# A change to a kernel

A Trainium2 kernel in raw Bass. Each change is traced through the code before it is run; then its result is given, and at the end why.

## The inputs

From the reference program:

~~~python
D_MODEL = 1024
BATCH = 1
SEQ = 1024
DEPTH = 1
N_MIXERS = 2
N_SB_LAYERS = (DEPTH + N_MIXERS - 1) // N_MIXERS
N_NSA_LAYERS = DEPTH // N_MIXERS
N_HEADS = 16
HEAD_DIM = 64
MIX_WIDTH = N_HEADS * HEAD_DIM
N_KV_HEADS = 4
GROUP = N_HEADS // N_KV_HEADS
SB_IN = 3 * MIX_WIDTH
NSA_IN = MIX_WIDTH + 6 * N_KV_HEADS * HEAD_DIM + 3 * N_HEADS
D_FF = ((8 * D_MODEL + 2) // 3 + 255) // 256 * 256
PLE_DIM = 256
Q_BLOCK = 128
REL_BUCKETS = 32
REL_MAX_DIST = 128
CMP_LEN = 32
CMP_STRIDE = 16
CMP_HIDDEN = 256
SEL_LEN = 64
SEL_TOPK = 16
WINDOW = 512
FORCED_SCORE = 100.0
EPS = 1e-6
_first_inputs = first_inputs
_narrow_inputs = first_inputs
EXPAND = 2
D_INNER = EXPAND * D_MODEL
D_CONV = D_INNER // 2
D_RET = D_INNER - D_CONV
RET_HEADS = 4
RET_QK_DIM = 256
RET_V_DIM = D_RET // RET_HEADS
CONV_WIDTH = 31
CHUNK = 128
ROPE_BASE = 10000.0
NORM_EPS = 1e-6
N_IN = 3 * D_CONV + 2 * RET_HEADS * RET_QK_DIM + 2 * D_RET
_first_inputs_2 = second_inputs
CHUNK_3 = 64
def setup_inputs(seed=0):
    out = dict(first_inputs(seed))
    for name, value in second_inputs(seed + 1).items():
        if name != "x":
            out[name + "_2"] = value
    for name, value in third_inputs(seed + 2).items():
        if name != "x":
            out[name + "_3"] = value
    return out
def setup_inputs(seed=0):
    import zlib
    import numpy as np
    out = dict(_drawn_inputs(seed))
    spreads = {}
    factors = {'conv_b_3': 2.71, 'ple_norm_w_3': 4.004}
    for name, (base, spread) in spreads.items():
        noise = np.random.default_rng([zlib.crc32(name.encode()), seed]).standard_normal(out[name].shape)
        drawn = base * np.exp(spread * noise) if base else spread * noise
        out[name] = __import__('jax').numpy.asarray(drawn.astype(out[name].dtype))
    for name, factor in factors.items():
        out[name] = (out[name] * factor).astype(out[name].dtype)
    return out
~~~

## The kernel

This version passes the check below. Parts that the changes do not touch are left out, as marked.

~~~python
from contextlib import ExitStack
import numpy as np
import concourse.bass as bass
from concourse import mybir
P = 128
D = 1024
KT = D // P
T = 1024
HALF = T // 2
F32 = mybir.dt.float32
F32R = mybir.dt.float32r
ACT = mybir.ActivationFunctionType
ALU = mybir.AluOpType
HEADS, HEAD_DIM = 16, 64
# ... lines 15 to 21 left out
RET_HEADS, RET_DIM = 4, 256
CHUNKS = T // P
TURN = 2.0 * np.pi
# ... lines 25 to 33 left out
SSD_TAPS = 4
# ... lines 35 to 61 left out
def pair_unit(m, th, paired=True):
# ... lines 63 to 67 left out
def attention_order():
# ... lines 69 to 83 left out
    unit_of.update({key: n for n, key in enumerate(start)})
    freed[:2] = FIRST_FREED
    for j, (within, names) in ATTN_FILL.items():
# ... lines 87 to 90 left out
        for key in keys:
            slot = min(int(done * 2 * within / total), 2 * within - 1)
            fills[8 * j + slot // 2, slot % 2].append(key)
# ... lines 94 to 104 left out
TURN_ORDER = [("in", 0)] + [x for i in range(4) for x in ([("in", i + 1)] if i < 3 else []) + [("out", i)]]
TURN_UNIT, TURN_PANEL, TURN_FREED = {}, {}, []
for _key in TURN_ORDER:
# ... lines 108 to 114 stand in the diff
CONV_DONE = [2 * (n + 1) for n in range(KT)]
S5_OUT_AFTER = {n + 8: n for n in range(8)}
DT_TURN, DT_SOFT, DT_DECAY, DEC_SUM = 10, 12, 13, 15
# ... lines 118 to 150 left out
MOD_BATCHES = 12
MOD_PRODUCTS = {2: MOD_BATCHES - 2, 8: MOD_BATCHES - 1}
MOD_SUMS = {2: MOD_BATCHES - 2, 5: MOD_BATCHES - 1}
MOD_ADDS = {6: MOD_BATCHES - 2, 12: MOD_BATCHES - 1}
MOD_LOAD = 4
MATS = ["ones", "ident", "after", "upto"]
NORMS = [("mix", 1), ("ffn", 1), ("ple", 1), ("first_final", 2), ("conv_ln", 1), ("second_final", 2), ("ple3", 1),
         ("last_final", 1)]
NORMS_OF = dict(NORMS)
ADDED_TILES = {"mix": 7, "conv_ln": 6, "ffn": 6, "ple": 6, "first_final": 6, "second_final": 4, "ple3": 6, "last_final": 6}
SUMS_OF = {_name: KT - ADDED_TILES.get(_name, 1) + 1 + (_n == 1) for _name, _n in NORMS}
MEAN_BANK, NORM_BANK = 4, {"conv_ln": 6}
SQUARES0, SUMMED0, ADDED0, ROOT0, INV0, SPLIT0 = {}, {}, {}, {}, {}, {}
for _i, (_name, _n) in enumerate(NORMS):
# ... lines 165 to 172 left out
def split_count(panel, part):
    if panel in SPLIT_TOGETHER:
        return 2 * panel + 2 * part + 1
    if panel - 1 in SPLIT_TOGETHER:
        return 2 * panel + 2 * part
    return 2 * panel + part + 1
# ... lines 179 to 196 left out
def build(nc, ins, out, last=None):
    run = [n for n, *_ in PHASES]
    if last:
        run = run[:run.index(last) + 1]
    n_panels = PANEL0[run[-1]] + TURNS[run[-1]] * PANELS[run[-1]]
    ctx = ExitStack()
    with ctx:
        sems = {}
        def S(name):
            if name not in sems:
                sems[name] = ctx.enter_context(nc.semaphore(name))
            return sems[name]
        def sb(name, shape, dt=F32, stack=ctx):
            return stack.enter_context(nc.sbuf_tensor(name, shape, dt))
        def dram(name, shape):
            return nc.dram_tensor(name, shape, F32, kind="Internal").ap()
        banks = [ctx.enter_context(nc.psum_tensor(f"bank{b}", [P, 512], F32)) for b in range(2)]
# ... lines 214 to 217 left out
        mats = sb("mats", [P, len(MATS), P])
        mod = sb("mod", [P, 24])
        modg = sb("modg", [P, KT])
        eps = sb("eps", [P, 1])
# ... lines 222 to 238 left out
        xl = sb("xl", [P, KT, T], F32R)
        raw = sb("raw", [P, 2, KT, P])
        wh = sb("wh", [P, 2, KT, P], F32R)
        wl = sb("wl", [P, 2, KT, P], F32R)
        M = {name: mats[:, i, :] for i, name in enumerate(MATS)}
        def col(name, i, n=1):
            return cols[:, COLS[name][0] + i:COLS[name][0] + i + n]
        def norm_buffers(stack):
            return dict(sq=sb("sq", [P, 2, T], F32, stack), hn=sb("hn", [P, 4, HALF], F32, stack))
        with ExitStack() as st:
# ... lines 249 to 289 left out
        with ExitStack() as st:
            tabs = sb("tabs", [P, 4, T], F32, st)
            qr = sb("qr", [P, 2, T], F32, st)
            kr = sb("kr", [P, 2, T], F32, st)
            vt = sb("vt", [P, CHUNKS, 2 * P], F32, st)
            ot = sb("ot", [P, 2, T], F32, st)
            rh = sb("rh", [P, 2, T], F32R, st)
            rl = sb("rl", [P, 2, T], F32R, st)
# ... lines 298 to 303 stand in the diff
            cv = sb("cv", [P, KT, T], F32, st)
            yh = sb("yh", [P, 4, T], F32R, st)
# ... lines 306 to 323 left out
        with ExitStack() as st:
# ... lines 325 to 334 left out
            state = sb("state", [P, D], F32, st)
# ... lines 336 to 351 left out
        spills = dram("spills", [3 * KT + 16, P, T])
        y_spill = dram("y_spill", [D, S5_TAU, S5_BLOCKS])
# ... lines 354 to 372 stand in the diff
        def at(i, c, b):
            return Count(None, c, b) if isinstance(i, int) else Count(i, c, b)
# ... lines 375 to 409 left out
        def _(sp):
# ... lines 411 to 433 left out
            else:
# ... lines 435 to 452 left out
                for c in range(CHUNKS):
# ... lines 454 to 457 left out
                    t = slice(c * P, (c + 1) * P)
# ... lines 459 to 472 left out
        def _(pool):
            nc.gpsimd.memset(eps[:, :], EPS).then_inc(S("eps"), 1)
            def split(panel, freed, back, gains=None, halves=range(2)):
                slot = panel.b % 2
                pool.wait_ge(S(f"panel_in{slot}"), panel.half(1) * 16)
                if gains is not None:
                    pool.wait_ge(S("setup"), 32)
                    nc.gpsimd.tensor_tensor(raw[:, slot], raw[:, slot],
                                            col(gains, 0, KT).unsqueeze(2).broadcast_to([P, KT, P]), ALU.mult
# ... lines 482 to 484 left out
                for part in halves:
                    k = slice(part * SLABS, (part + 1) * SLABS)
                    if freed is not None and part == 0:
                        pool.wait_ge(S("unit_half"), freed.value(-back))
                    if freed is not None and part == 1:
                        pool.wait_ge(S("unit_done"), freed.value())
                    nc.gpsimd.tensor_copy(wh[:, slot, k], raw[:, slot, k]).then_inc(S("panel_high"), 1)
                    pool.wait_ge(S("panel_high"), split_count(panel.b, part) if panel.i is None else panel.double(part + 1))
# ... lines 493 to 522 left out
        def _(pe):
# ... lines 524 to 542 left out
            def split_done(panel, part):
                pe.wait_ge(S("panel_split"), split_count(panel.b, part) if panel.i is None else panel.double(part + 1))
# ... lines 545 to 590 left out
                        mm = nc.tensor.transpose(banks[2 + c][:, p * P:(p + 1) * P], pb[:, c, p, :, :], M["ident"])
# ... lines 592 to 602 left out
            def s5_inputs(n):
# ... lines 604 to 607 left out
                for p in range(4):
                    for c in range(2):
                        for par in range(2):
                            rows = slice(par * S5_N, (par + 1) * S5_N)
                            mm = nc.tensor.matmul(banks[4 + c][rows, p * P:(p + 1) * P], w1[:, n % 2, c, p, rows],
                                                  u5[:, 8 * n + 2 * p + par, :], start=True, stop=True,
                                                  skip_group_check=True)
# ... lines 615 to 645 left out
                    mm = nc.tensor.matmul(banks[NORM_BANK.get(name, 2) + th][:, :], M["ones"],
                                          x[:, th * HALF:(th + 1) * HALF], start=k == last_added, stop=k == KT - 1)
                    if th or k == KT - 1:
                        mm.then_inc(S("norm_summed"), 1)
            def norm_sum(name, k):
# ... lines 651 to 657 left out
                ones = M["ones"][:, 0:1]
# ... lines 659 to 665 left out
                for a, (x, weights, to) in enumerate(parts):
                    sums = banks[4][:, to].rearrange("p (n c) -> p n c", c=KT)
                    for c in range(CHUNKS):
                        mm = nc.tensor.matmul(sums[:, :, c], x[:, c * P:(c + 1) * P], weights,
                                              start=k == last_added and c == 0 and a == 0, stop=k == KT - 1,
                                              skip_group_check=True)
                mm.then_inc(S("norm_summed"), 1)
            def norm_spread(name, row, bank, sem):
# ... lines 674 to 697 left out
                    mm = nc.tensor.matmul(banks[6][:, m:m + 1], msum[:, m * P:(m + 1) * P], M["ones"][:, 0:1],
                                          start=m == 0, stop=True, skip_group_check=True)
# ... lines 700 to 736 left out
            def scores(g, c):
                if g >= STEPS or c not in parts(g):
                    return
                j, i, w = g // 8, g % 8, part_width(g, c)
                last_unit = ATTN_UNIT["k", j, 1]
                for th in range(2):
                    evicted(pe, units("attn") + (last_unit - 1 + th))
                for a in range(2):
                    n = parts_before(g, c) + a
                    if n >= 3:
                        pe.wait_ge(S("sig_done"), n - 2)
                    rows = slice(a * HEAD_DIM, (a + 1) * HEAD_DIM)
                    mm = nc.tensor.matmul(banks[2 + n % 3][:, :w], qT[rows, j % 2, i * P:(i + 1) * P],
                                          kT[rows, j % 2, c * HALF:c * HALF + w], start=True, stop=True)
                    mm.then_inc(S("scores_ready"), 1)
            def turn_weights(g, c):
                if c not in parts(g):
                    return
                for a in range(2):
# ... lines 756 to 759 left out
                    for q in range(part_width(g, c) // P):
                        s = c * HALF + q * P
                        mm = nc.tensor.transpose(banks[6 + n % 2][:, q * P:(q + 1) * P], ab[:, g % 2, a, s:s + P],
                                                 M["ident"])
                    mm.then_inc(S("at_full"), 1)
            def values(g):
                j, i = g // 8, g % 8
                if i % 4 == 0 and g:
                    pe.wait_ge(S("ol_ready"), 2 * j + i // 4)
                if i == 0:
                    for u in range(4):
                        evicted(pe, a_unit(("v", j // 2, u)))
                pe.wait_ge(S("at_ready"), parts_before(g + 1))
                t = slice(i % 4 * P, (i % 4 + 1) * P)
                for s in range(i + 1):
                    keys = slice(0, P - 1 if s == i else P)
                    for a in range(2):
                        rows = slice(a * HEAD_DIM, (a + 1) * HEAD_DIM)
                        c0 = j % 2 * P + a * HEAD_DIM
                        mm = nc.tensor.matmul(banks[5][rows, t], vtok[keys, j // 2 % 2, s, c0:c0 + HEAD_DIM],
                                              at_[keys, a, s * P:(s + 1) * P], start=s == 0, stop=s == i,
                                              skip_group_check=True)
                mm.then_inc(S("value_done"), 1)
            first_pair(units("attn"), panels("attn"), "mix")
            scores(0, 0)
            for key in ATTN_START[4:]:
                attn_project(key)
                if key[2] == 1:
                    scores(1, 0)
            for g in range(STEPS):
                turn_weights(g, 0)
                scores(g + 2, 0)
# ... lines 792 to 794 left out
                scores(g + 2, 1)
                values(g)
# ... lines 797 to 867 left out
            def retention(n):
                for m in range(4):
                    tile_x(ret_unit("qk", n) + 2 * m, ret_panel("qk", n) + m)
# ... lines 871 to 908 stand in the diff
                        mm = nc.tensor.matmul(banks[2 + th][:, :], M["ones"], ot[:, m, th * HALF:(th + 1) * HALF],
                                              start=m == 0, stop=m == 1)
                    mm.then_inc(S("ret_sum"), 1)
                if n + 1 < RET_HEADS:
                    ret_v(n + 1, 0)
                else:
                    pe.wait_ge(S("mean_acc"), KT)
                    for th in range(2):
                        nc.tensor.matmul(banks[MEAN_BANK + th][:, :], M["ones"], conv_sum[:, th * HALF:(th + 1) * HALF],
                                         start=True, stop=True).then_inc(S("mean_sum"), 1)
                pe.wait_ge(S("o_square"), n * 2 + 2)
                for th in range(2):
# ... lines 921 to 927 stand in the diff
                out_two(ret_unit("out", n), ret_panel("out", n), rh, rl,
                        "conv_ln" if n == RET_HEADS - 1 else None,
# ... lines 930 to 935 left out
            def hidden_and_out(name, high, low, sem, norm, in_high=xh, in_low=xl, split=None):
                for kind, i in TURN_ORDER:
# ... lines 938 to 944 left out
                    else:
                        pe.wait_ge(S(sem), i * 4 + 4)
                        s = slice(2 * (i % 2), 2 * (i % 2) + 2)
# ... lines 948 to 953 left out
            if "s5_u" in run:
# ... lines 955 to 965 left out
                for th in range(2):
                    bank_free(units("dt") + th)
                    t = slice(th * HALF, (th + 1) * HALF)
# ... lines 969 to 975 left out
                def dt_turn():
                    for th in range(2):
                        evicted(pe, units("dt") + th)
                    for c in range(CHUNKS):
                        mm = nc.tensor.transpose(banks[2][:, c * SSD_HEADS:(c + 1) * SSD_HEADS],
                                                 dt_rows[:, c * P:(c + 1) * P], M["ident"][0:SSD_HEADS, 0:SSD_HEADS])
                    mm.then_inc(S("dt_step"), 1)
                def dec_sum():
                    pe.wait_ge(S("da_ready"), 1)
                    for r, name in enumerate(("upto", "after", "ones")):
                        mm = nc.tensor.matmul(banks[3][:, r * P:(r + 1) * P], M[name],
# ... lines 987 to 1000 left out
            def ssd_turn_x(c):
                pe.wait_ge(S(f"f_in{c % 2}"), (c // 2 + 1) * 16)
                for q in range(8):
                    mm = nc.tensor.transpose(banks[q // 4][:, q % 4 * P:(q % 4 + 1) * P], f[:, c % 2, q, :], M["ident"])
                mm.then_inc(S("x_turned"), 1)
            def ssd_turn_b(c):
                if c:
                    pe.wait_ge(S("state_ready"), c + 1)
                for q in range(SSD_GROUPS):
                    mm = nc.tensor.transpose(banks[6][:, q * P:(q + 1) * P], f[:, c % 2, 8 + q, :], M["ident"])
# ... lines 1011 to 1016 left out
            def ssd_decays(c):
                pe.wait_ge(S("mt_ready"), c + 1)
                for q in range(4):
# ... lines 1020 to 1023 left out
                    nc.tensor.matmul(banks[seg_banks[q]][:, :], M["after"],
                                     mt[:, 4 * q:4 * q + 4, :].rearrange("p h t -> p (h t)"),
                                     start=True, stop=True).then_inc(S("seg_done"), 1)
            def ssd_direct(c):
# ... lines 1028 to 1031 left out
                for q in range(KT):
                    nc.tensor.matmul(banks[2 + q // 4][:, q % 4 * P:(q % 4 + 1) * P], f[:, c % 2, q, :], dd[:, q, :],
                                     start=q % 4 == 0, stop=False, skip_group_check=True)
            def ssd_intra(c):
                pe.wait_ge(S("w_masked"), c + 1)
                for hd in range(SSD_HEADS):
                    mm = nc.tensor.matmul(banks[2 + hd // 8][:, hd % 8 * SSD_P:(hd % 8 + 1) * SSD_P], lt[:, hd, :],
                                          xd[:, hd * SSD_P:(hd + 1) * SSD_P], start=False, stop=True,
                                          skip_group_check=True)
                mm.then_inc(S("intra_done"), 1)
            def ssd_inter(c):
# ... lines 1043 to 1045 left out
                for g in range(SSD_GROUPS):
                    mm = nc.tensor.matmul(banks[4 + g // 2][:, g % 2 * 256:(g % 2 + 1) * 256], f[:, c % 2, 12 + g, :],
                                          state[:, g * 256:(g + 1) * 256], start=True, stop=True)
# ... lines 1049 to 1069 left out
                    mm = nc.tensor.matmul(banks[7][:, :], M["ones"],
                                          sq2[:, :].rearrange("p (g m t) -> p g m t", g=SSD_GROUPS, m=2)[:, :, m, :],
                                          start=m == 0, stop=m == 1)
# ... lines 1073 to 1122 left out
        def _(act):
# ... lines 1124 to 1128 left out
            def side_high(n):
                act.wait_ge(S("side_in"), 16 * n)
                A(ph[:, :, :], pf[:, :, :], ACT.Copy).then_inc(S("ph_ready"), 1)
# ... lines 1132 to 1143 left out
            def norm_root(name):
                if NORMS_OF[name] == 1:
                    load_functions(EXP_AND_LN)
                    for th in range(2):
                        b = banks[NORM_BANK.get(name, 2) + th][:, :]
                        act.wait_ge(S("norm_summed"), SUMMED0[name] + SUMS_OF[name] - 1 + th)
                        A(b, b, ACT.Ln, bias=eps[:, 0:1], scale=1.0 / D).then_inc(S("norm_root"), 1)
                        act.wait_ge(S("norm_root"), ROOT0[name] + th + 1)
                        A(b, b, ACT.Exp, scale=-0.5).then_inc(S("norm_spread"), 1)
# ... lines 1153 to 1161 left out
            def norm_high(name, i, mode="split"):
# ... lines 1163 to 1165 left out
                if mode == "silu":
                    A(x, x, ACT.Silu, bias=col("conv_ln_b_2", k)).then_inc(S("norm_silu"), 1)
# ... lines 1168 to 1178 left out
            def attn_take(key):
# ... lines 1180 to 1189 left out
                else:
# ... lines 1191 to 1193 left out
                    A(vtok[:, i % 2, 2 * u:2 * u + 2, :], banks[u % 2][:, :].rearrange("p (c n) -> p c n", n=2 * P),
                      ACT.Copy).then_inc(S(f"bank_free{u % 2}"), 1)
            act.dma_start(cols[:, :], ins["cols"]).then_inc(S("setup"), 16)
            act.dma_start(mats[:, :, :], ins["mats"]).then_inc(S("setup"), 16)
# ... lines 1198 to 1203 left out
            act.wait_ge(S("eps"), 1)
# ... lines 1205 to 1222 left out
            def take_turned(g, c):
# ... lines 1224 to 1228 left out
                for a in range(2):
                    n = parts_before(g, c) + a
                    act.wait_ge(S("at_full"), n + 1)
                    A(at_[:, a, c * HALF:c * HALF + w], banks[6 + n % 2][:, :w], ACT.Copy).then_inc(S("at_ready"), 1)
# ... lines 1233 to 1239 left out
            A(s5c[:, 8, :], s5c[:, 6, :], ACT.Sin, scale=0.5).then_inc(S("s5_act"), 1)
# ... lines 1241 to 1245 left out
            for g in range(STEPS):
# ... lines 1247 to 1255 left out
                if g % 4 == 3:
# ... lines 1257 to 1260 left out
                    A(oh[:, j % 2, half * HALF:(half + 1) * HALF], banks[5][:, :], ACT.Copy
                      ).then_inc(S("oh_ready"), 1)
            if "ffn_first" in run:
# ... lines 1264 to 1273 left out
                def hidden(unit, gh_before, parity, first=False):
                    for m in range(2):
# ... lines 1276 to 1279 left out
                        for th in range(2):
                            evicted(act, unit + (4 * m + pair_unit(1, th, paired)))
                            A(gh[:, parity, m, th * HALF:(th + 1) * HALF], gt[:, th, :], ACT.Copy
# ... lines 1283 to 1299 left out
            def side_take(name, norm):
                for m in range(2 * KT):
                    th = m % 2
                    produced(act, units(name) + m)
                    A(side[:, m // 2, th * HALF:(th + 1) * HALF], banks[th][:, :], ACT.Copy
# ... lines 1305 to 1336 left out
            def conv_take(n, j, th):
# ... lines 1338 to 1341 left out
                A(sv[:, n % 2, j, th * HALF:(th + 1) * HALF], banks[u.b % 2][:, :], (ACT.Sigmoid, ACT.Copy)[j]
# ... lines 1343 to 1367 left out
            def ret_v(hd, half, unit=None):
                for u in (2 * half, 2 * half + 1) if unit is None else (2 * half + unit,):
                    produced(act, ret_unit("v", hd) + u)
                    A(vt[:, 2 * u:2 * u + 2, :], banks[u % 2][:, :].rearrange("p (c n) -> p c n", n=2 * P), ACT.Copy
# ... lines 1372 to 1375 left out
            def retention(n):
                act.wait_ge(S("rope_done"), n * 8 + 8)
                if n == 0:
                    act.wait_ge(S("gates_stored"), 2 * KT * 16)
# ... lines 1380 to 1399 stand in the diff
                act.wait_ge(S("o_centered"), n * 4 + 4)
                for m in range(2):
                    A(qr[:, m, :], ot[:, m, :], ACT.Square).then_inc(S("o_square"), 1)
                if n + 1 < RET_HEADS:
                    ret_v(n + 1, 0)
# ... lines 1405 to 1413 stand in the diff
                    act.wait_ge(S("conv_stored1"), (KT // 2 - 1) * 16)
                if n == RET_HEADS - 1:
                    cv_load(CONV_LOADS[2])
                for th in range(2):
                    t = slice(th * HALF, (th + 1) * HALF)
                    for m in range(2):
                        act.wait_ge(S("ry_done"), n * 4 + (2 * th + m + 1))
                        A(rh[:, m, t], ot[:, m, t], ACT.Copy).then_inc(S("rh_ready"), 1)
# ... lines 1422 to 1425 left out
                else:
# ... lines 1427 to 1429 left out
                    for k, tile in enumerate(LN_TILES):
# ... lines 1431 to 1438 left out
            if "pw" in run:
# ... lines 1440 to 1443 left out
                def pw_high(i, u):
                    m, th = pair_tile(u, i == 0)
                    evicted(act, turn_unit("pw", "in", i) + u)
                    A(yh[:, 2 * (i % 2) + m, th * HALF:(th + 1) * HALF], yt[:, u % 2, :], ACT.Copy
# ... lines 1448 to 1494 left out
            def ssd_steps(c, part):
# ... lines 1496 to 1498 left out
                for hd in range(8 * part, 8 * part + 8):
                    mm = A(mt[:, hd, :], M["upto"], ACT.Copy, scale=da[:, c, hd:hd + 1])
                if part:
                    mm.then_inc(S("mt_ready"), 1)
            if "s5_u" in run:
                norm_highs("second_final", taken={
                    PAIR_TAKEN[m]: lambda m=m: spill_tile(units("s5_u"), m, 0, m, ACT.Copy, True) for m in range(2)})
                spill_tiles("s5_u", 0, ACT.Copy, True, True)
                act.wait_ge(S("h_kept"), 4 * KT)
                act.dma_start(h_spill[:, :, :], h[:, :, :]).then_inc(S("h_moved"), 16)
                def s5_kernel(n):
# ... lines 1510 to 1512 left out
                    for par in range(2):
                        mm = A(gm[:, :, :].rearrange("p (q a) h -> p a q h", a=2)[:, par],
                               banks[6 + par][:, 0:4 * S5_H].rearrange("p (q h) -> p q h", h=S5_H), ACT.Copy)
# ... lines 1516 to 1524 left out
                    for c in range(2):
                        mm = A(w1[:, n % 2, c], banks[2 + c][:, :].rearrange("p (q n) -> p q n", n=P), ACT.Copy)
                    mm.then_inc(S("w1_ready"), 1)
                def s5_inputs(n):
# ... lines 1529 to 1531 left out
                    for c in range(2):
                        mm = A(s5[:, c, 4 * n:4 * n + 4, :], banks[4 + c][:, :].rearrange("p (q b) -> p q b", b=P),
                               ACT.Copy)
# ... lines 1535 to 1548 left out
                def first_tap(e):
# ... lines 1550 to 1554 left out
                    A(spill[:, e % 2, :], xc[:, e % 2, 0:T], ACT.Identity, bias=col("conv_b_3", e),
                      scale=col("conv_w_3", e * SSD_TAPS)).then_inc(S("x_first"), 1)
                def take_xbc(e):
                    if e >= 2:
                        act.wait_ge(S("xo_ready"), e - 1)
                    for th in range(2):
                        produced(act, xbc_unit(e) + th)
                        A(xc[:, e % 2, SSD_TAPS - 1 + th * HALF:SSD_TAPS - 1 + (th + 1) * HALF], banks[th][:, :],
                          ACT.Copy).then_inc(S(f"bank_free{th}"), 1)
# ... lines 1564 to 1588 left out
                def softplus():
# ... lines 1590 to 1593 left out
                    A(dtmp[:, :, :], dtmp[:, :, :], ACT.Exp, scale=-1.0).then_inc(S("dt_step"), 1)
                    act.wait_ge(S("dt_step"), 4)
                    A(dtmp[:, :, :], dtmp[:, :, :], ACT.Ln, bias=1.0).then_inc(S("dt_step"), 1)
# ... lines 1597 to 1638 left out
            def ssd_take_b(c):
# ... lines 1640 to 1642 left out
                A(bt[:, :], banks[6][:, :], ACT.Copy).then_inc(S("bt_ready"), 1)
# ... lines 1644 to 1648 left out
            def ssd_root(c):
# ... lines 1650 to 1653 left out
                A(banks[7][:, :], banks[7][:, :], ACT.Exp, scale=-0.5).then_inc(S("rs_ready"), 1)
# ... lines 1655 to 1678 left out
            if "glu" in run:
# ... lines 1680 to 1687 left out
                for k in range(KT):
# ... lines 1689 to 1697 left out
                    A(y5h[:, k, :], yg[:, k % 2, :], ACT.Copy).then_inc(S("yg_high"), 1)
# ... lines 1699 to 1736 left out
        def _(dve):
# ... lines 1738 to 1770 left out
            def norm_split(name, gain, mode="split", src=h, taken={}):
                hn, n0 = nb["hn"], SPLIT0[name]
                spread = 2 * INV0[name]
                def scale(i):
# ... lines 1775 to 1833 left out
            link(V.tensor_copy(own_key[:, T - P:T], M["ident"]))
# ... lines 1835 to 2027 left out
            def conv_input(n):
# ... lines 2029 to 2031 left out
                for th in range(2):
                    for j in range(2):
                        evicted(dve, unit + pair_unit(j, th, n == 0))
                    o, t = CONV_TAPS - 1 + th * HALF, slice(th * HALF, (th + 1) * HALF)
# ... lines 2036 to 2039 left out
            def conv_tap(n, k, acc, out):
                for th in range(2):
                    t = slice(th * HALF, (th + 1) * HALF)
# ... lines 2043 to 2057 left out
            def last_taps(many):
                nonlocal taps_done
                last = lambda th: last_acc[:, th * HALF:(th + 1) * HALF]
                for k in range(taps_done, min(taps_done + many, CONV_TAPS)):
                    conv_tap(KT - 1, k, last, last)
                    taps_done = k + 1
                    if taps_done == CONV_TAPS:
                        conv_added(KT - 1, last_acc[:, :])
# ... lines 2066 to 2097 left out
            def retention(n):
                dve.wait_ge(S("tabs_in"), n * 16 + 16)
                for x, dst in enumerate((qr, kr)):
                    u0 = ret_unit("qk", n) + 4 * x
                    cos, sin = tabs[:, 2 * x, :], tabs[:, 2 * x + 1, :]
                    for th in range(2):
                        t = slice(th * HALF, (th + 1) * HALF)
# ... lines 2105 to 2108 left out
                    last_taps(2)
                    for th in range(2):
                        t = slice(th * HALF, (th + 1) * HALF)
# ... lines 2112 to 2116 left out
                        V.tensor_tensor(rt[:, 0, :], sin[:, t], banks[th][:, :], ALU.mult)
                        V.tensor_tensor(rt[:, 1, :], cos[:, t], banks[th][:, :], ALU.mult
                                        ).then_inc(S(f"bank_free{th}"), 1)
                        evicted(dve, u0 + (2 + th))
                        V.tensor_tensor(dst[:, 0, t], dst[:, 0, t], rt[:, 0, :], ALU.subtract
                                        ).then_inc(S("rope_done"), 1)
                        V.tensor_tensor(dst[:, 1, t], dst[:, 1, t], rt[:, 1, :], ALU.add
# ... lines 2124 to 2141 stand in the diff
                                               ).then_inc(S("o_centered"), 1)
                if n == RET_HEADS - 1:
                    for k in range(LN_FIRST):
# ... lines 2145 to 2151 stand in the diff
                                               ALU.mult, ALU.mult).then_inc(S("r_scaled"), 1)
                    for m in range(2):
                        dve.wait_ge(S("r_scaled"), n * 4 + (2 * th + m + 1))
                        V.scalar_tensor_tensor(ot[:, m, t], ot[:, m, t], col("ret_gn_b_2", 2 * n + m), rg[:, m, t],
                                               ALU.add, ALU.mult).then_inc(S("ry_done"), 1)
                for th in range(2):
                    t = slice(th * HALF, (th + 1) * HALF)
                    for m in range(2):
                        dve.wait_ge(S("rh_ready"), n * 4 + (2 * th + m + 1))
                        mm = V.tensor_tensor(rl[:, m, t], ot[:, m, t], rh[:, m, t].bitcast(F32), ALU.subtract)
# ... lines 2162 to 2166 left out
            if "pw" in run:
# ... lines 2168 to 2177 left out
                def pw_low(i, u):
                    m, th = pair_tile(u, i == 0)
                    t, y = slice(th * HALF, (th + 1) * HALF), 2 * (i % 2) + m
# ... lines 2181 to 2207 left out
            if "s5_u" in run:
# ... lines 2209 to 2216 left out
                def powers(n, first):
                    r = []
                    for c in range(2):
                        q = s5p[:, c, first:first + S5_TAU, 4 * n:4 * n + 4]
                        q = q if first else q[:, ::-1]
                        r.append(q.rearrange("p a q -> p q a").unsqueeze(3).broadcast_to([P, 4, S5_TAU, S5_H]))
                    return r
                def over_tau(t):
                    return [x.unsqueeze(2).broadcast_to([P, 4, S5_TAU, S5_H]) for x in t]
                def s5_kernel(n):
                    if n:
                        dve.wait_ge(S("gm_done"), n)
                    q = [s5c[:, c, 4 * n:4 * n + 4].unsqueeze(2).broadcast_to([P, 4, S5_H]) for c in range(2)]
# ... lines 2230 to 2268 left out
                def within_run(j):
                    shape = [P, 2, S5_PAIRS, S5_RUNS]
                    a = [powers_a[:, c, :, 0:1].unsqueeze(1).broadcast_to(shape) for c in range(2)]
# ... lines 2272 to 2413 left out
            if "ssd_out" in run:
# ... lines 2415 to 2418 left out
                V.memset(state[:, :], 0.0).then_inc(S("state_ready"), 1)
                V.tensor_tensor(dd[:, :, :], M["ident"].unsqueeze(1).broadcast_to([P, KT, P]),
                                col("ssd_D_3", 0, KT).unsqueeze(2).broadcast_to([P, KT, P]), ALU.mult
                                ).then_inc(S("dd_ready"), 1)
# ... lines 2423 to 2438 left out
            if "glu" in run:
                dve.wait_ge(S("h_moved"), 32)
                for k in range(KT):
                    for u in (2 * k, 2 * k + 1):
                        m, th = pair_tile(u, k < 2)
                        t = slice(th * HALF, (th + 1) * HALF)
# ... lines 2445 to 2449 left out
                def glu_low(i, m):
                    for th in range(2):
                        t, y = slice(th * HALF, (th + 1) * HALF), 2 * (i % 2) + m
# ... lines 2453 to 2455 left out
                for kind, i in TURN_ORDER:
# ... lines 2457 to 2463 left out
                    for m in range(2):
                        for th in range(2):
                            e, t = 4 * i + 2 * m + th, slice(th * HALF, (th + 1) * HALF)
# ... lines 2467 to 2476 left out
            if "gate3" in run:
                gate_add("gate3", 1, "last_final")
                dve.wait_ge(S("norm_spread"), 2 * INV0["last_final"] + 2)
                for k in range(KT):
                    for th in range(2):
                        t = slice(th * HALF, (th + 1) * HALF)
                        V.scalar_tensor_tensor(h[:, k, t], h[:, k, t], col("final_norm_w_3", k), banks[2 + th][:, :],
                                               ALU.mult, ALU.mult).then_inc(S("h_final"), 1)
def lay_out(a):
# ... lines 2486 to 2491 left out
    def pack(parts):
        s = np.stack(parts)
# ... lines 2494 to 2521 left out
    for kind, hd in RET_ORDER:
        parts = {"qk": (3, 4), "v": (5,), "out": ()}[kind]
        stream += [w2[part * KT + 2 * hd + m] for part in parts for m in range(2)]
# ... lines 2525 to 2531 left out
    wdt = np.zeros((D, 2 * P), np.float32)
# ... lines 2533 to 2541 left out
    stream = np.stack(stream).reshape(len(stream), P, KT * P)
    cols = np.zeros((P, N_COLS), np.float32)
    for name, (c, n) in COLS.items():
        w = np.asarray(a[name])
# ... lines 2546 to 2548 left out
        elif name == "s5_D_3":
            cols[:, c:c + n] = np.tile(w.reshape(S5_GROUPS, S5_H).T, (S5_TAU, 1))
        elif name == "ssd_D_3":
            cols[:, c:c + n] = np.repeat(w.reshape(-1), SSD_P).reshape(n, P).T
        elif name in ("dt_bias_3", "A_log_3"):
            cols[:, c:c + n] = np.broadcast_to(w.reshape(1, n), (P, n))
        else:
            cols[:, c:c + n] = w.reshape(n, P).T
    row, column = np.arange(P)[:, None], np.arange(P)[None, :]
    mats = np.stack([np.ones((P, P)), row == column, row > column, row <= column], 1).astype(np.float32)
    def feature_major(x):
        return np.ascontiguousarray(x.T.reshape(-1, P, x.shape[0]).transpose(1, 0, 2))
    maps = {"wstream": stream, "mod_w": mod_w, "cols": cols, "mats": mats, "x": feature_major(a["x"][0]),
            "p1": feature_major(a["p"][0, 0]), "p3": feature_major(a["p_3"][0, 0])}
    def pairs(x):
        x = x.reshape((S5_PAIRS, 2, S5_N) + x.shape[2:])
        return np.moveaxis(x, 0, 2).reshape((P, S5_PAIRS) + x.shape[3:])
    dt = np.broadcast_to(a["s5_log_dt_3"][0][:, None], (S5_GROUPS, S5_N))
    maps["s5_small"] = np.stack([pairs(a["s5_A_re_3"][0]), pairs(a["s5_A_im_3"][0]), pairs(dt)], 1)
    bc = np.stack([pairs(a["s5_B_re_3"][0]), pairs(a["s5_B_im_3"][0]),
# ... lines 2569 to 2572 left out
def rope_tables():
    half = RET_DIM // 2
    inv = (1.0 / (np.float32(10000.0) ** np.linspace(0.0, 1.0, half, dtype=np.float32))).astype(np.float32)
    theta = (np.arange(T, dtype=np.float32)[None, :] * inv[:, None]).astype(np.float64)
    out = np.zeros((RET_HEADS, P, 4, T), np.float32)
    for hd in range(RET_HEADS):
        g = 1.0 - 2.0 ** (-5.0 - hd)
        t = np.arange(T, dtype=np.float64)
        dq, dk = g ** t, g ** -t * RET_DIM ** -0.5
        for j, (f, d) in enumerate(((np.cos, dq), (np.sin, dq), (np.cos, dk), (np.sin, dk))):
            out[hd, :, j] = f(theta) * d
    return out
def kernel(**inputs):
# ... lines 2586 to 2589 left out
    for name, a in lay_out({k: np.asarray(v) for k, v in inputs.items()}).items():
        a = np.ascontiguousarray(a)
# ... lines 2592 to 2597 left out
    return np.ascontiguousarray(y.transpose(2, 1, 0)).reshape(1, T, D)
~~~

## The check

Each version is built for the chip and then run in the instruction-level simulator with its race detector on. The run must end, and the outputs must be finite and agree with the reference within bounds. A version can fail by a data race, a semaphore race, a deadlock, NaN or inf, wrong values, a read of memory that it has not written, or a refusal by the build. The simulator fills memory that was never written with NaN and refuses most reads of bytes that still belong to an earlier tile. The race detector takes semaphore waits and drains, with what follows from them, as order. Queue order serves between TensorE's matmuls and transposes, except in the row-tile case below; on another engine it does not order a compute instruction's write after an earlier compute instruction's read, whatever the distance. It also counts as data races, when nothing orders them, two engines on one PSUM bank and 32-partition quadrant, reads included; two matmuls from different row tiles of one tiling mode into one bank and quadrant; and two Pool instructions in which different Q7 cores both read or both write the same 16 partitions, the cores being counted from each operand's start partition. A wait on an engine's compute instruction covers its earlier compute instructions. Most reads of SBUF or PSUM bytes last written under another tensor's name are refused, padding included.

## Change 1, to the kernel above

~~~diff
--- before.py
+++ after.py
@@ -108,7 +108,9 @@
     _u = sum({"in": 4, "out": 16}[k] for k, _ in TURN_UNIT)
     TURN_UNIT[_key], TURN_PANEL[_key] = _u, len(TURN_FREED)
     TURN_FREED += [_u + n for n in {"in": [2, 4], "out": [8, 16]}[_key[0]]]
-TAPS_STEP = 4
+RET_SPAN = 256
+RET_SPANS = T // RET_SPAN
+TAPS_IN_SPAN = 2
 CONV_LOADS = [2, 4, 0, 6]
 LN_TILES = [_k + _m for _k in CONV_LOADS for _m in range(2)]
 LN_FIRST = 4
@@ -298,6 +300,7 @@
             pt = sb("pt", [P, 2, HALF], F32, st)
             rt = sb("rt", [P, 2, HALF], F32, st)
             rg = tabs[:, 0:2, :]
+            ktok, ret_state = rt[:, 0, :], rt[:, 1, :]
         with ExitStack() as st:
             cg = sb("cg", [P, 2, T], F32, st)
             pad_3 = sb("pad_norms3", [P, 2 * T], F32, st)
@@ -354,19 +357,6 @@
         h_spill = dram("h_spill", [P, KT, T])
         wstream = ins["wstream"]
         block = ctx.enter_context(nc.Block())
-        ret_steps = [(th, i) for th in range(2) for i in range(4 * th + 4)]
-        ret_col = [max(0, i * P - th * HALF) for th, i in ret_steps]
-        RS = len(ret_steps)
-        ret_diag_no, n_ = [], 0
-        for th, i in ret_steps:
-            n_ += i >= 4 * th
-            ret_diag_no.append(n_ if i >= 4 * th else 0)
-        ret_rest_no, n_ = [], 0
-        for s_, c0 in enumerate(ret_col):
-            rest = not ret_diag_no[s_] or c0 + P < HALF
-            n_ += rest
-            ret_rest_no.append(n_ if rest else 0)
-        ret_rest_no.append(n_)
         seg_banks = [5, 0, 1, 5]
         def settled(eng):
             eng.wait_ge(S("setup"), 32)
@@ -871,38 +861,71 @@
                 evicted(pe, ret_unit("v", n) + 2)
                 evicted(pe, ret_unit("v", n) + 3)
                 pe.wait_ge(S("rope_done"), n * 8 + 6)
-                def probs_ready(s):
-                    if ret_rest_no[s]:
-                        pe.wait_ge(S("p_rest"), n * ret_rest_no[-1] + ret_rest_no[s])
-                    if ret_diag_no[s]:
-                        pe.wait_ge(S("p_diag"), n * 8 + ret_diag_no[s])
-                def scores(s):
-                    th, i = ret_steps[s]
-                    c0 = ret_col[s]
-                    if s >= 2:
-                        probs_ready(s - 2)
-                    if th and not i:
+                def kept(c, part):
+                    return 2 * (n * (RET_SPANS - 1) + c) + part
+                def span(c):
+                    return slice(c * RET_SPAN, (c + 1) * RET_SPAN)
+                def scores(c):
+                    if c == 2:
                         pe.wait_ge(S("rope_done"), n * 8 + 8)
-                    for k in range(2):
-                        mm = nc.tensor.matmul(banks[4 + s % 2][:, c0:], kr[:, k, i * P:(i + 1) * P],
-                                              qr[:, k, th * HALF + c0:(th + 1) * HALF], start=k == 0, stop=k == 1)
+                    o = banks[4 + c % 2]
+                    for j in range(2):
+                        for k in range(2):
+                            mm = nc.tensor.matmul(o[:, 256 * j:256 * j + RET_SPAN - j * P],
+                                                  kr[:, k, (2 * c + j) * P:(2 * c + j + 1) * P],
+                                                  qr[:, k, c * RET_SPAN + j * P:(c + 1) * RET_SPAN],
+                                                  start=k == 0, stop=k == 1, skip_group_check=True)
                     mm.then_inc(S("ret_scores"), 1)
-                def values(s):
-                    th, i = ret_steps[s]
-                    c0 = ret_col[s]
-                    probs_ready(s)
-                    if i == 0 and th:
-                        pe.wait_ge(S("o_ready"), n * 4 + 2)
+                def turn_keys(c):
+                    for j in range(2):
+                        for k in range(2):
+                            mm = nc.tensor.transpose(banks[3][:, (2 * j + k) * P:(2 * j + k + 1) * P],
+                                                     kr[:, k, (2 * c + j) * P:(2 * c + j + 1) * P], M["ident"])
+                    mm.then_inc(S("keys_and_state"), 1)
+                def values(c):
+                    pe.wait_ge(S("p_rest"), n * RET_SPANS + c + 1)
+                    pe.wait_ge(S("p_diag"), n * RET_SPANS + c + 1)
+                    if c >= 2:
+                        pe.wait_ge(S("o_ready"), n * RET_SPANS + c - 1)
+                    o = banks[6 + c % 2]
+                    for j in range(2):
+                        for m in range(2):
+                            mm = nc.tensor.matmul(o[:, m * RET_SPAN + j * P:(m + 1) * RET_SPAN],
+                                                  vt[:, 2 * c + j, m * P:(m + 1) * P],
+                                                  pt[:, c % 2, 256 * j:256 * j + RET_SPAN - j * P],
+                                                  start=j == 0 and m == 0, stop=c == 0 and j == 1,
+                                                  skip_group_check=True)
+                    if c == 0:
+                        mm.then_inc(S("ret_values"), 1)
+                def earlier_values(c):
+                    pe.wait_ge(S("keys_state_kept"), kept(c - 1, 2))
                     for m in range(2):
-                        mm = nc.tensor.matmul(banks[6 + m][:, c0:], vt[:, i, m * P:(m + 1) * P],
-                                              pt[:, s % 2, c0:], start=i == 0, stop=i == 4 * th + 3,
-                                              skip_group_check=True)
+                        for k in range(2):
+                            mm = nc.tensor.matmul(banks[6 + c % 2][:, m * RET_SPAN:(m + 1) * RET_SPAN],
+                                                  ret_state[:, k * RET_DIM + m * P:k * RET_DIM + (m + 1) * P],
+                                                  qr[:, k, span(c)], start=False, stop=k == 1, skip_group_check=True)
                     mm.then_inc(S("ret_values"), 1)
+                def state(c):
+                    pe.wait_ge(S("keys_state_kept"), kept(c, 1))
+                    for j in range(2):
+                        for k in range(2):
+                            mm = nc.tensor.matmul(banks[2][:, k * RET_DIM:(k + 1) * RET_DIM],
+                                                  ktok[:, (2 * j + k) * P:(2 * j + k + 1) * P], vt[:, 2 * c + j, :],
+                                                  start=c == 0 and j == 0 and k == 0, stop=c == RET_SPANS - 2 and j == 1,
+                                                  skip_group_check=True)
+                    mm.then_inc(S("keys_and_state"), 1)
                 scores(0)
-                for s in range(RS):
-                    if s + 1 < RS:
-                        scores(s + 1)
-                    values(s)
+                turn_keys(0)
+                scores(1)
+                for c in range(RET_SPANS):
+                    values(c)
+                    if c:
+                        earlier_values(c)
+                    if c + 1 < RET_SPANS:
+                        state(c)
+                    if c + 2 < RET_SPANS:
+                        turn_keys(c + 1)
+                        scores(c + 2)
                 pe.wait_ge(S("o_ready"), n * 4 + 4)
                 for th in range(2):
                     for m in range(2):
@@ -921,7 +944,7 @@
                     for m in range(2):
                         mm = nc.tensor.matmul(banks[2 + th][:, :], M["ones"], qr[:, m, th * HALF:(th + 1) * HALF],
                                               start=m == 0, stop=m == 1)
-                    mm.then_inc(S("r_summed"), 1)
+                    mm.then_inc(S("ret_sum"), 1)
                 if n + 1 < RET_HEADS:
                     ret_v(n + 1, 1)
                 pe.wait_ge(S("rl_ready"), n * 2 + 1)
@@ -1380,20 +1403,31 @@
                 act.dma_start(rg, gate_spill[1, 2 * n:2 * n + 2].rearrange("k p t -> p k t")).then_inc(S("rg_in"), 16)
                 if n == RET_HEADS - 1:
                     conv_store(KT - 1)
-                for s, (th, j) in enumerate(ret_steps):
-                    if ret_rest_no[s]:
-                        c0 = ret_col[s] + (P if ret_diag_no[s] else 0)
-                        act.wait_ge(S("ret_scores"), n * RS + (s + 1))
-                        if ret_diag_no[s]:
-                            act.wait_ge(S("p_diag"), n * 8 + ret_diag_no[s])
-                        if s >= 2:
-                            act.wait_ge(S("ret_values"), n * RS + (s - 1))
-                        A(pt[:, s % 2, c0:], banks[4 + s % 2][:, c0:], ACT.Copy).then_inc(S("p_rest"), 1)
-                    if j == 4 * th + 3:
-                        act.wait_ge(S("ret_values"), n * RS + (s + 1))
-                        for m in range(2):
-                            A(ot[:, m, th * HALF:(th + 1) * HALF], banks[6 + m][:, :], ACT.Copy
-                              ).then_inc(S("o_ready"), 1)
+                def kept(c, part):
+                    return 2 * (n * (RET_SPANS - 1) + c) + part
+                def rest(c):
+                    act.wait_ge(S("ret_scores"), n * RET_SPANS + c + 1)
+                    if c >= 2:
+                        act.wait_ge(S("ret_values"), n * RET_SPANS + c - 1)
+                    A(pt[:, c % 2, P:RET_SPAN], banks[4 + c % 2][:, P:RET_SPAN], ACT.Copy).then_inc(S("p_rest"), 1)
+                def keep_keys(c):
+                    act.wait_ge(S("keys_and_state"), kept(c, 1))
+                    A(ktok, banks[3][:, :], ACT.Copy).then_inc(S("keys_state_kept"), 1)
+                def keep_state(c):
+                    act.wait_ge(S("keys_and_state"), kept(c, 2))
+                    A(ret_state, banks[2][:, :], ACT.Copy).then_inc(S("keys_state_kept"), 1)
+                rest(0)
+                keep_keys(0)
+                rest(1)
+                for c in range(RET_SPANS):
+                    act.wait_ge(S("ret_values"), n * RET_SPANS + c + 1)
+                    A(ot[:, :, c * RET_SPAN:(c + 1) * RET_SPAN],
+                      banks[6 + c % 2][:, :].rearrange("p (m t) -> p m t", m=2), ACT.Copy).then_inc(S("o_ready"), 1)
+                    if c + 1 < RET_SPANS:
+                        keep_state(c)
+                    if c + 2 < RET_SPANS:
+                        keep_keys(c + 1)
+                        rest(c + 2)
                 if n == RET_HEADS - 1:
                     for k in CONV_LOADS[:2]:
                         cv_load(k)
@@ -1405,9 +1439,9 @@
                 load_functions(EXP_AND_LN)
                 for th in range(2):
                     b = banks[2 + th][:, :]
-                    act.wait_ge(S("r_summed"), n * 2 + th + 1)
-                    A(b, b, ACT.Ln, bias=eps[:, 0:1], scale=1.0 / RET_DIM).then_inc(S("r_log"), 1)
-                    act.wait_ge(S("r_log"), n * 2 + th + 1)
+                    act.wait_ge(S("ret_sum"), n * 4 + th + 3)
+                    A(b, b, ACT.Ln, bias=eps[:, 0:1], scale=1.0 / RET_DIM).then_inc(S("r_spread"), 1)
+                    act.wait_ge(S("r_spread"), n * 4 + 2 * th + 1)
                     A(b, b, ACT.Exp, scale=-0.5).then_inc(S("r_spread"), 1)
                 if n == 0:
                     act.wait_ge(S("conv_stored0"), KT // 2 * 16)
@@ -2124,18 +2158,19 @@
                                         ).then_inc(S("rope_done"), 1)
                     if x == 0:
                         last_taps(2)
-                for s, c0 in enumerate(ret_col):
-                    if s == TAPS_STEP:
-                        last_taps(6)
-                    if ret_diag_no[s]:
-                        dve.wait_ge(S("ret_scores"), n * RS + (s + 1))
-                        if s >= 2:
-                            dve.wait_ge(S("ret_values"), n * RS + (s - 1))
-                        V.tensor_tensor(pt[:, s % 2, c0:c0 + P], banks[4 + s % 2][:, c0:c0 + P], M["upto"], ALU.mult
-                                        ).then_inc(S("p_diag"), 1)
+                for c in range(RET_SPANS):
+                    dve.wait_ge(S("ret_scores"), n * RET_SPANS + c + 1)
+                    if c >= 2:
+                        dve.wait_ge(S("ret_values"), n * RET_SPANS + c - 1)
+                    diag = slice(0, 2 * RET_SPAN)
+                    V.tensor_tensor(pt[:, c % 2, diag].rearrange("p (j t) -> p j t", j=2)[:, :, 0:P],
+                                    banks[4 + c % 2][:, diag].rearrange("p (j t) -> p j t", j=2)[:, :, 0:P],
+                                    M["upto"].unsqueeze(1).broadcast_to([P, 2, P]), ALU.mult).then_inc(S("p_diag"), 1)
+                    if c + 1 < RET_SPANS:
+                        last_taps(TAPS_IN_SPAN)
                 dve.wait_ge(S("o_ready"), n * 4 + 4)
                 for th in range(2):
-                    dve.wait_ge(S("ret_sum"), n * 2 + (th + 1))
+                    dve.wait_ge(S("ret_sum"), n * 4 + (th + 1))
                     for m in range(2):
                         o = ot[:, m, th * HALF:(th + 1) * HALF]
                         V.scalar_tensor_tensor(o, banks[2 + th][:, :], -1.0 / RET_DIM, o, ALU.mult, ALU.add
@@ -2145,7 +2180,7 @@
                         ln_center(k)
                 dve.wait_ge(S("rg_in"), n * 16 + 16)
                 for th in range(2):
-                    dve.wait_ge(S("r_spread"), n * 2 + th + 1)
+                    dve.wait_ge(S("r_spread"), n * 4 + 2 * th + 2)
                     t = slice(th * HALF, (th + 1) * HALF)
                     for m in range(2):
                         V.scalar_tensor_tensor(ot[:, m, t], ot[:, m, t], col("ret_gn_g_2", 2 * n + m), banks[2 + th][:, :],
~~~

### Trace

1. Hunks in order.
- Constants: `TAPS_STEP` goes; `RET_SPAN = 256`, `RET_SPANS = 4`, `TAPS_IN_SPAN = 2` come.
- `ktok, ret_state` become views of `rt[:, 0, :]` and `rt[:, 1, :]`, each [128, 512] fp32.
- The tables `ret_steps`, `ret_col`, `RS`, `ret_diag_no`, `ret_rest_no` go.
- TensorE `retention`: `scores` into `banks[4 + c % 2]`, `turn_keys` into `banks[3]`, `values` and `earlier_values` into `banks[6 + c % 2]`, `state` into `banks[2]`; new semaphores `keys_and_state`, `keys_state_kept`.
- The variance sum increments `ret_sum` instead of `r_summed`.
- ScalarE `retention`: `rest`, `keep_keys`, `keep_state`, and a copy of one span into `ot`.
- ScalarE Ln/Exp: `r_log` is folded into `r_spread`; the wait moves to `ret_sum`.
- VectorE: one masked multiply per span from `banks[4 + c % 2]` into `pt`; `last_taps(2)` three times; new `ret_sum` count.
- VectorE: new `r_spread` count.

2. `scores(c)`, shapes. For c=0: j=0 writes bank 4 columns 0:256 from `kr` tokens 0:128 and `qr` 0:256; j=1 writes columns 256:384 from `kr` 128:256 and `qr` 128:256. Could the `start` at j=1, k=0 spoil group j=0? The Trainium skill, page "PSUM — Partial Sum Buffer", states that such a matmul clears bits over the bank and leaves data. Group j=0 has finished both k by then, so its data stays. The wait `rope_done >= n*8+6` covers the first half of the tokens; c=2 reaches token 512 and waits for `n*8+8`. `turn_keys(2)` reads `kr` 512:768 and is issued after `scores(2)`, hence behind that wait.

3. Readers of the score bank, head 0, span 0. TensorE: `mm.then_inc(S("ret_scores"), 1)` brings `ret_scores` to 1. ScalarE `rest(0)`: `act.wait_ge(S("ret_scores"), 1)`, then `A(pt[:, 0, 128:256], banks[4][:, 128:256], ACT.Copy)`. VectorE, c=0: `dve.wait_ge(S("ret_scores"), 1)`, then `V.tensor_tensor(...)` reading `banks[4]` columns 0:128 and 256:384 on all 128 partitions.

Does anything order these two reads? The removed ScalarE block held `if ret_diag_no[s]: act.wait_ge(S("p_diag"), n * 8 + ret_diag_no[s])` before its copy. The new `rest` has no `p_diag` wait. Earlier ScalarE waits are `rope_done` 8 and `gates_stored`; `rope_done` is incremented by VectorE instructions that precede the masked multiply, so it does not cover it. The VectorE loop waits on `ret_scores` and, for c≥2, `ret_values` before its multiply; it never waits on `p_rest`. Both engines are released by the same increment and read bank 4 on all four quadrants. The check counts two engines on one bank and quadrant as a race, reads included, and the PSUM page above reports a collision for a ScalarE read against a VectorE read even at disjoint columns. This is a data race at n=0, c=0.

4. The same pair on later spans. c=1: both wait `ret_scores >= 2` and read bank 5. c=2: both wait `ret_scores >= 3` and `ret_values >= 1`; the latter follows `p_rest` 1 and `p_diag` 1, which concern span 0 only. c=3 matches with 4 and 2. The race recurs on every span.

5. Reuse of score banks and `pt`. `scores(2)` rewrites bank 4 after `values(0)` waited `p_rest >= 1` and `p_diag >= 1`, so both readers are done. `pt[:, 0]` is rewritten at c=2 behind `ret_values >= 1`. `values` reads `pt` columns 0:256 and 256:384: VectorE writes 0:128 and 256:384, ScalarE 128:256. Every byte read has a writer, and the writers are disjoint.

6. `keys_and_state` counts, n=0. TensorE order: turn_keys(0)=1, state(0)=2, turn_keys(1)=3, state(1)=4, turn_keys(2)=5, state(2)=6. `kept(c, part) = 2c + part` gives 1, 2, 3, 4, 5, 6, and head 1 starts at `2 * 3 = 6`. ScalarE copies in the same order. `turn_keys(1)` rewrites bank 3 after `state(0)` waited `keys_state_kept >= 1`. `keep_keys(1)` rewrites `ktok` behind count 3, which covers `state(0)`. `state(1)` adds into bank 2 after `earlier_values(1)` waited `keys_state_kept >= 2`. `keep_state(1)` rewrites `ret_state` behind count 4, from a matmul issued after `earlier_values(1)`. No wait asks for an increment that depends on itself: `values(0)` needs `rest(0)`, `state(0)` needs `keep_keys(0)`, both early on ScalarE.

7. `rt` shared with the rope code. ScalarE writes `ktok` after `act.wait_ge(S("rope_done"), n * 8 + 8)`, the last VectorE read of `rt`. For head n+1, VectorE rewrites `rt` after its waits on `ret_sum` of head n, whose matmuls follow `earlier_values(3)`. The tensor name is `rt` in both uses. Whether `last_acc` or `conv_tap` use `rt` lies in lines left out.

8. Accumulation in banks 6, 7 and 2. `values`: `start` only at j=0, m=0; m=1 finds its bits clear at columns 256:512 and overwrites; j=1 adds on 128:256 and 384:512; `earlier_values` adds on all 512. `state(0)`: k=0 starts, k=1 overwrites columns 256:512, later matmuls add. No other `start` hits bank 2 before the sums, which follow `o_ready >= n*4+4`. That copy is ScalarE's last in the loop and covers `keep_state(2)` and `keep_keys(2)`. Since `rope_tables` folds `g ** t` and `g ** -t` into q and k, an undecayed sum of key-value products is the right state. Bank 6 is rewritten at c=2 behind `o_ready >= 1`.

9. Banks 2 and 3 at the start of a head. For n≥1, VectorE reads them at `r_scaled` of head n−1, before the rope work that `rope_done >= n*8+6` covers. For n=0 the earlier users of these banks are in lines left out.

10. `ret_sum` and `r_spread`. TensorE now gives four `ret_sum` increments per head: means 1, 2 and variances 3, 4. VectorE waits `n*4 + th + 1`, ScalarE `n*4 + th + 3`. `r_spread` per head: Ln 1, Exp 2, Ln 3, Exp 4; ScalarE waits 1 and 3, VectorE 2 and 4. Each semaphore has one incrementing engine, and the counts match. `o_ready` stays at four per head.

11. Taps and operands. `last_taps(6)` becomes three calls of 2, so the total per head is unchanged at 6. GpSimd touches nothing new; the VectorE multiply has one PSUM input; the PSUM writes are fp32 and within one bank; ScalarE's new copies write SBUF. `RET_DIM = 256` fits `ret_state` at 2 × 256 columns. Two semaphores are added and two removed.

12. Weighing. Counts, accumulation flags and buffer reuse close at the printed lines. The one fault found is in step 3: ScalarE's `rest(0)` and VectorE's masked multiply read `banks[4]` with no wait between them, because the `p_diag` wait on ScalarE went with the removed block. It is missing on every schedule and is met at the first span of the first head. The forecast is a data race, a PSUM bank conflict between two readers.

Verdict before the run: it fails with a data race (chance of passing: 4 in 100).

### Result

The version failed with a data race.

~~~text
PsumBankConflict: PSUM bank conflict (core 0): Activation READ(bank4) and the earlier DVE READ(bank4) both use PSUM bank 4, partitions 0-31, and nothing orders them: the earlier instruction is DVE instruction #1520 and engine Activation is only synchronized with DVE instructions through #1519.
Prior Instruction I-24587 : DVE TensorTensor wait:S[ret_scores]>=1 out=[dt.float32@pt_set:[[1024, 128], [256, 2], [1, 128]]] in=[dt.float32@bank4_set:[[512, 128], [256, 2], [1, 128]], dt.float32@mats_set+384:[[512, 128], [0, 2], [1, 128]]] op=AluOpType.mult  update:S[p_diag]++1
Current Instruction I-20021 : ACT Activation wait:S[ret_scores]>=1 out=[dt.float32@pt_set+128:[[1024, 128], [1, 128]]] in=[dt.float32@bank4_set+128:[[512, 128], [1, 128]], 0, 1, 0] func=ActivationFunctionType.Copy  update:S[p_rest]++1
~~~

## Trying a fix

Step 3 found it: Activation I-20021 is `rest(0)`, DVE I-24587 the masked multiply, both released by `ret_scores` >= 1 on `bank4`; ordering through #1519 misses #1520. `rest` needs the removed `p_diag` wait, counted per span, which also mends step 4's spans.

~~~diff
--- before.py
+++ after.py
@@ -1408,4 +1408,5 @@
                 def rest(c):
                     act.wait_ge(S("ret_scores"), n * RET_SPANS + c + 1)
+                    act.wait_ge(S("p_diag"), n * RET_SPANS + c + 1)
                     if c >= 2:
                         act.wait_ge(S("ret_values"), n * RET_SPANS + c - 1)
~~~

VectorE increments `p_diag` once per span, so `n * RET_SPANS + c + 1` orders each copy after that span's multiply. No cycle shows: for c >= 2 the multiply waits for `ret_values`, which ScalarE has already awaited for that span, and `rest(0)` and `rest(1)` need only early scores. Left-out `conv_tap` lines and earlier users of banks 2 and 3 or `rt` could still hide a second fault; success is likely. Chance of passing: 85 in 100.

The patched version passed the check.

The run confirms that the restored order is enough for the check in every span and head; the patched version was not run on a chip. The wait cures the fault and keeps the whole change. It gives up an overlap that the bank rule forbids, and it also holds ScalarE behind the `last_taps` calls between the multiplies. A VectorE wait on `p_rest` before its multiply would be another place; that version was not run.

## Why change 1 failed

The rule comes from the Trainium skill, page "PSUM — Partial Sum Buffer": two engines may not use one bank and 32-partition quadrant at once, reads and disjoint columns included. Before the change ScalarE's copy waited on `p_diag` in each step in which VectorE read the bank too.

A chip could give wrong results too (not run): that page reports a collision error when two such reads overlap in time, and mostly wrong data for colliding readers.

The trace in hindsight. Step 3 decided it, and the run bears it out at head 0, span 0.

Step 11 is false in "the total per head is unchanged at 6". Six is only the replaced part. The printed rope code adds three calls of `last_taps(2)`, so the printed lines request 12 taps per head, before and after.

Steps 7 and 9 rested on left-out lines: other users of `rt`, and earlier users of banks 2 and 3. The patched version keeps those accesses and passes, which settles both doubts for the simulator. Step 4's recurrence on spans 1 to 3 was not shown by a run of its own, as the message names the first span; the added wait covers those spans too.

To carry over. When a rewrite keeps two engines on one PSUM bank and 32-partition quadrant, reads and different columns included, list the waits of the removed block and check that the waits that remain still order the two accesses, directly or through other instructions. A shared wait on the producer's semaphore does not order the two readers.
